# A change to a kernel

A Trainium2 kernel in raw Bass. Each change is traced through the code before it is run; then its result is given, and at the end why.

## The inputs

From the reference program:

~~~python
D_MODEL = 1024
BATCH = 1
SEQ = 512
DEPTH = 1
N_Q_HEADS = 16
N_KV_HEADS = 2
HEAD_DIM = 64
Q_PER_KV = N_Q_HEADS // N_KV_HEADS
WINDOW = 128
BLOCK = 128
ROPE_THETA = 500000.0
ROPE_DIM = HEAD_DIM // 4
ATTN_W = N_Q_HEADS * HEAD_DIM
KV_W = N_KV_HEADS * HEAD_DIM
CONV_CH = D_MODEL
CONV_WIDTH = 31
D_FF = 2816
PLE_DIM = 256
EPS = 1e-6
NEG_INF = -1e30
SPLIT_SIZES = (ATTN_W, KV_W, KV_W, 2 * CONV_CH, 2 * D_MODEL)
D_IN = sum(SPLIT_SIZES)
CHUNK = 64
MIX_WIDTH = D_MODEL
POOL_WIDTH = MIX_WIDTH // 2
POOL_WINDOWS = (2, 4, 8, 16)
POOL_GROUPS = len(POOL_WINDOWS)
POOL_GROUP_DIM = POOL_WIDTH // POOL_GROUPS
DN_WIDTH = MIX_WIDTH - POOL_WIDTH
DN_HEADS = 4
DN_HEAD_DIM = DN_WIDTH // DN_HEADS
CONV_K = 4
IN_COLS = POOL_WIDTH + 4 * DN_WIDTH + 2 * DN_HEADS
MEM_LEN = 256
XA_HEADS = 4
XA_HEAD_DIM = D_MODEL // XA_HEADS
D_FF_2 = 4 * D_MODEL
_drawn_inputs = setup_inputs
def setup_inputs(seed=0):
    out = dict(first_inputs(seed))
    for name, value in second_inputs(seed + 1).items():
        if name != "x":
            out[name + "_2"] = value
    return out
def setup_inputs(seed=0):
    import zlib
    import numpy as np
    out = dict(_drawn_inputs(seed))
    spreads = {}
    factors = {'q_norm': 8.0,
     'k_norm': 8.0,
     'sinks': 8.0,
     'dw_b': 4.417,
     'conv_ln_g': 2.899,
     'conv_ln_b': 8.0,
     'ffn2_norm': 2.922,
     'ple_gate_norm': 5.893,
     'a_log_2': 3.201,
     'dt_bias_2': 8.0,
     'dn_out_norm_g_2': 4.824,
     'norm_xattn_g_2': 8.0,
     'mem_norm_g_2': 8.0,
     'norm_mlp_g_2': 7.014}
    for name, (base, spread) in spreads.items():
        noise = np.random.default_rng([zlib.crc32(name.encode()), seed]).standard_normal(out[name].shape)
        drawn = base * np.exp(spread * noise) if base else spread * noise
        out[name] = __import__('jax').numpy.asarray(drawn.astype(out[name].dtype))
    for name, factor in factors.items():
        out[name] = (out[name] * factor).astype(out[name].dtype)
    return out
~~~

## The kernel

This version passes the check below. Parts that the changes do not touch are left out, as marked.

~~~python
import numpy as np
T, D = 512, 1024
EPS = 1e-6
NHEAD, NKV = 16, 2
DFF, DFF2, MEM = 2816, 4096, 256
DNH = 4
NEG = -1e30
def gain_layout():
    out, at = {}, 0
    for name, n in (("ffn1_norm", 8), ("mix_norm", 8), ("q_norm", 1), ("k_norm", 1), ("sinks", 16),
                    ("dw_w", 248), ("dw_b", 8), ("conv_ln_g", 8), ("conv_ln_b", 8), ("ffn2_norm", 8),
                    ("ple_norm", 8), ("ple_gate_norm", 8), ("norm_mix_g_2", 8), ("pool_scale_2", 4),
# ... lines 13 to 68 left out
    def tick(self, kind, *names, by=1):
        kind = f"{self.tag}_{kind}"
        self.count[kind] = self.count.get(kind, 0) + by
        for name in names:
            assert name not in self.book.new, name
            self.book.new[name] = kind, self.count[kind]
        return self.sem(kind), by
    def wait_ge(self, *name):
        if self.book.known is None:
            return
        kind, value = self.book.known[name]
        if self.met.get(kind, 0) < value:
            self.met[kind] = value
            self.e.wait_ge(self.sem(kind), value)
def build(nc, io, book, plan):
# ... lines 84 to 88 left out
    MUL, ADD, SUB = ALU.mult, ALU.add, ALU.subtract
    GL, GN = gain_layout()
    ctx = ExitStack()
    with ctx:
# ... lines 93 to 95 left out
        def at(name, off, shape, dt=F32):
            n = 2 if dt == BF16 else 4
            for s in shape[1:]:
                n *= s
            assert base + off + n <= limit, (name, base + off + n - limit)
            return nc.alloc_sbuf_tensor_at(name, shape, dt, offset=base + off)
# ... lines 102 to 109 left out
        RAWS, WS = 3, 3
        x = glob("x", [128, 8, T])
        Hh, Hl = glob("Hh", [128, 8, T], F32R), glob("Hl", [128, 8, T], F32R)
        raw = [glob(f"raw{i}", [128, 1024]) for i in range(RAWS)]
        whi = [glob(f"whi{i}", [128, 1024], F32R) for i in range(WS)]
        wlo = [glob(f"wlo{i}", [128, 1024], F32R) for i in range(WS)]
        scr = [glob(f"scr{i}", [128, T]) for i in range(6)]
        acc = glob("acc", [128, T])
        Rt = glob("Rt", [128, T])
        cg = glob("cg", [128, 260])
        gains = glob("gains", [128, GN])
        small = glob("small", [128, 512])
        CB = cursor[0]
        c1 = at("c1", CB, [128, 1152])
        maskB = at("maskB", CB + 4608, [128, 256], BF16)
        identB = at("identB", CB + 5120, [128, 128], BF16)
        c2 = at("c2", CB, [128, 1088])
        PB = CB + 5376
        ident, ones, epsc = cg[:, 0:128], cg[:, 128:256], cg[:, 256:257]
        perm, ropeC, ropeS = c1[:, 0:128], c1[:, 128:640], c1[:, 640:1152]
        inclT = c2[:, 0:128]
# ... lines 131 to 149 stand in the diff
        H2h, H2l = at("H2h", PB + 32768, [128, 8, T], F32R), at("H2l", PB + 49152, [128, 8, T], F32R)
        off = [PB]
# ... lines 152 to 186 left out
        def cols(name, n):
            if name not in small_at:
                small_at[name] = small_next[0]
                small_next[0] += n
                assert small_next[0] <= 512
            return small[:, small_at[name]:small_at[name] + n]
        def gcol(name, j=0, n=1):
            a = GL[name][0] + j
            return gains[:, a:a + n]
        out_r = io["out"].rearrange("(j p) t -> p j t", p=128)
        x_r = io["x"].rearrange("(j p) t -> p j t", p=128)
        make = lambda kind: ctx.enter_context(nc.semaphore(f"s_{kind}"))
        pieces, ends, held_by, bank_of, starts_at = [], {}, {}, {}, [0]
# ... lines 200 to 207 stand in the diff
            n = len(blocks[tag])
            out = [("up", 0)]
# ... lines 210 to 219 left out
        def tensor_program(pe):
            e = pe.e
            def take(key, pin=False):
                b = ring.pop(0)
                if not pin:
                    ring.append(b)
                bank_of[key] = b
                if b in held_by:
                    pe.wait_ge("free", held_by[b])
                held_by[b] = key
                return banks[b]
# ... lines 231 to 265 left out
            def spread(key, diag, nb=4, pin=False):
                b = take(("R", key), pin)
                pe.wait_ge("diag", key)
                e.matmul(b[:, 0:128 * nb], ones, diag[:, 0:128 * nb], start=True, stop=True).then_inc(*pe.tick("spread", ("spread", key)))
# ... lines 270 to 290 left out
            def gated(j, part):
                gemm(("ca" if part == 0 else "cb", j), "w_in", 0, 8, [(1280 + 1024 * part + 128 * j, 128)], Hh, Hl, "mix", pin=part == 0)
                if part:
                    ring.append(bank_of["ca", j])
# ... lines 295 to 302 left out
            ssq, ssk = take("ssq", pin=True), take("ssk", pin=True)
            pe.wait_ge("ld", "c1")
            def rope_stats(tile):
# ... lines 306 to 320 stand in the diff
                    for b in range(4):
                        ins = e.transpose(bv[:, 128 * b:128 * b + 128], scr[2][:, 128 * b:128 * b + 128], ident)
                    ins.then_inc(*pe.tick("turn", ("vt",)))
# ... lines 324 to 352 stand in the diff
                        for u in range(2):
                            o = 256 * par + 128 * u
                            ins = e.transpose(b[:, o:o + 128], P8[:, 4 * pr + 2 * u + par, 128 * kb:128 * kb + 128], ident)
                    ins.then_inc(*pe.tick("turn", ("tr", i, kb)))
            def pv(i):
                n, kv, pr = groups[i]
                b = take(("pv", i))
                todo = [(kb, par) for kb in range(1 if n == 0 else 0, 2) for par in range(2)]
                for a, (kb, par) in enumerate(todo):
                    pe.wait_ge("pt", i, kb)
# ... lines 363 to 402 stand in the diff
                gemm(("wo", j), "w_out", 0, 8, [(128 * j, 128)], moh, mol, "mo")
# ... lines 404 to 695 left out
        def sync_program(sp):
            e = sp.e
            before = {}
            def load(key, dst, src):
                e.dma_start(dst, src).then_inc(*sp.tick(f"ld_{key}", ("ld", key), by=16))
            def weights(upto):
                for i in range(before.get("at", 0), min(upto, len(plan))):
# ... lines 703 to 719 stand in the diff
            weights(ends["cp", 7] + 2)
            sp.wait_ge("lo", "mo", 7)
            load("p", pin[:, :, :], io["p"].rearrange("(j p) t -> p j t", p=128))
# ... lines 723 to 732 left out
        def scalar_program(act):
            e = act.e
            before = {}
            def weights(upto):
                for i in range(before.get("at", 0), min(upto, len(plan))):
                    n = plan[i]["n"]
                    act.wait_ge("raw", i)
                    if i >= WS:
                        act.wait_ge("piece", i - WS)
                    e.copy(whi[i % WS][:, 0:n], raw[i % RAWS][:, 0:n]).then_inc(*act.tick("whi", ("whi", i)))
# ... lines 743 to 748 stand in the diff
                if j >= 3:
                    act.wait_ge("sum", name, j - 2)
                d = acc[:, 0:n] if j == 0 else scr[3 + j % 2][:, 0:n]
                e.activation(d, src, AF.Square).then_inc(*act.tick("sq", ("sq", name, j)))
# ... lines 753 to 755 left out
            def deviation(key, n, scale, *frees):
                act.wait_ge("cols", key)
                e.activation(cols(("sd", key), n), ps(("cols", frees[0] if frees else key))[:, 0:n], AF.Sqrt, bias=epsc, scale=scale).then_inc(
                    *act.tick("sd", ("sd", key), ("free", ("cols", frees[0] if frees else key))))
# ... lines 760 to 773 left out
            def ffn(tag, name, prev, glu_, following):
                for what, b in ffn_order(tag):
                    for f in range(f0[tag][b], f0[tag][b] + blocks[tag][b]) if what == "up" else ():
                        after((tag, "u", f))
# ... lines 778 to 786 stand in the diff
            e.dma_start(gains[:, :], io["gains"]).then_inc(*act.tick("ld_gains", ("ld", "gains"), by=16))
            for j in range(3):
                e.dma_start(x[:, j, :], x_r[:, j, :]).then_inc(*act.tick(f"ld_x{j}", ("ld", f"x{j}"), by=16))
# ... lines 790 to 793 left out
                norm_tile("f1", "ffn1_norm", j, x[:, j, :], Hh)
# ... lines 795 to 802 left out
                norm_tile("mix", "mix_norm", j, x[:, j, :], Hh)
            ffn("f1", "f1", None, glu, to_mix)
            def sigmoid_gate(j):
                act.wait_ge("cb_r", j)
                s = scr[j % 3] if j < 4 else scr[3 + j % 2]
                e.activation(s[:, :], s[:, :], AF.Sigmoid).then_inc(*act.tick("sig", ("cb_s", j)))
# ... lines 809 to 819 left out
            def rope(tile):
                s, g = scr[3 + tile % 2], scr[tile % 2]
                act.wait_ge("gemm", ("rope", tile))
                if tile >= 2:
                    act.wait_ge("rope_ss", tile - 2)
# ... lines 825 to 837 stand in the diff
                    act.wait_ge("vt")
                    act.wait_ge("vp0")
                    act.wait_ge("r", "mix")
                    for b in range(4):
                        for par in range(2):
                            ins = e.activation(vp[:, b, :, par, 64 * par:64 * par + 64],
                                               ps("vt")[:, 128 * b:128 * b + 128].rearrange("p (h d) -> p h d", h=2), AF.Copy,
# ... lines 845 to 853 stand in the diff
                nm, sm, es, rd = (cols((w, i % 4), 4) for w in ("nm", "sm", "es", "rd"))
                fac = rq[:, 16:80].rearrange("p (b h) -> p b h", b=4)[:, n, 8 * kv + 4 * pr:8 * kv + 4 * pr + 4]
                P4 = P8[:, 4 * pr:4 * pr + 4, :]
# ... lines 857 to 859 left out
                for u in range(2):
                    for par in range(2):
                        h = 2 * u + par
                        b = ps(("sc", i, par))
                        ins = e.activation(P4[:, h, lo:256], b[:, 256 * u + lo:256 * u + 256], AF.Exp, bias=nm[:, h:h + 1],
                                           scale=fac[:, h:h + 1], accum_out=sm[:, h:h + 1])
                        if u == 1:
                            ins.then_inc(*act.tick("soft", ("free", ("sc", i, par)), *([("exp", i)] if par else [])))
                act.wait_ge("es", i)
# ... lines 869 to 877 stand in the diff
                    act.wait_ge("pv", i - 2)
                for kb in range(1 if n == 0 else 0, 2):
                    act.wait_ge("tr", i, kb)
                    e.copy(PT[:, kb, :, 2 * pr:2 * pr + 2, :], ps(("tr", i, kb))[:, :].rearrange("p (h a c) -> p h a c", h=2, a=2)).then_inc(
                        *act.tick("pt", ("pt", i, kb), ("free", ("tr", i, kb))))
            def pv(i):
                n, kv, pr = groups[i]
                j = 4 * kv + 2 * pr
# ... lines 886 to 905 stand in the diff
                if i + 2 < len(groups):
# ... lines 907 to 927 stand in the diff
            def ln_silu(j):
                act.wait_ge("ln", j)
                e.activation(upad[:, j, 32:544], upad[:, j, 32:544], AF.Silu, bias=gcol("conv_ln_b", j), scale=gcol("conv_ln_g", j)).then_inc(*act.tick("silu", ("c", j)))
# ... lines 931 to 943 stand in the diff
                act.wait_ge("lo", "c", 7)
                high(moh[:, j, :], scr[j % 3][:, :], "mo", j)
# ... lines 946 to 973 left out
                norm_tile("gate", "ple_gate_norm", j, x[:, j, :], H2h)
# ... lines 975 to 1016 left out
                e.activation(cols(("sd", key), 16), ps(("cols", key))[:, 0:16], AF.Sqrt, bias=epsc, scale=1.0).then_inc(
                    *act.tick("sd", ("sd", key), ("free", ("cols", key))))
# ... lines 1019 to 1267 left out
        def vector_program(dve):
            e = dve.e
            before = {}
            def weights(upto):
# ... lines 1272 to 1283 stand in the diff
                dve.wait_ge("hi", xn, k)
                e.tensor_tensor(dst, src, hi.bitcast(F32), SUB).then_inc(*dve.tick("lo", ("lo", xn, k), *more))
            def add_square(name, j, n=T):
                dve.wait_ge("sq", name, j)
                if j > 1:
                    dve.wait_ge("sum", name, j - 1)
                e.tensor_tensor(acc[:, 0:n], acc[:, 0:n], scr[3 + j % 2][:, 0:n], ADD).then_inc(*dve.tick("sum", ("sum", name, j)))
# ... lines 1291 to 1296 left out
            def reciprocal(key, n):
                dve.wait_ge("sd", key)
                e.reciprocal(cols(("r", key), n), cols(("sd", key), n)).then_inc(*dve.tick("r", ("r", key)))
                return cols(("r", key), n)
            def diagonal(key, c, d, *up):
                dve.wait_ge(*up)
                nb = c.shape[1]
                e.tensor_tensor(d[:, 0:128 * nb].rearrange("p (b c) -> p b c", b=nb), ident.unsqueeze(1).to_broadcast([128, nb, 128]),
                                c.unsqueeze(2).to_broadcast([128, nb, 128]), MUL).then_inc(*dve.tick("diag", ("diag", key)))
            def norm_R(name, n=4):
                diagonal(name, reciprocal(name, n), scr[5], "r", name)
            def times_R(out, src, kind, *names, n=T):
                return e.tensor_tensor(out, src, Rt[:, 0:n], MUL).then_inc(*dve.tick(kind, *names))
# ... lines 1310 to 1334 left out
                norm_tile("f1", "ffn1_norm", j, x[:, j, :], Hh, Hl)
                if j == 1:
                    weights(1)
            dve.wait_ge("ld", "cg")
            norm_R("f1")
# ... lines 1340 to 1348 stand in the diff
                        norm_tile("mix", "mix_norm", j, x[:, j, :], Hh, Hl)
            conv_at = [0]
            def conv(n):
                for at_ in range(conv_at[0], min(conv_at[0] + n, 248)):
                    j, k = at_ // 62 * 2 + at_ % 2, at_ % 62 // 2
                    a = cacc[j % 2][:, :]
                    src, wk = upad[:, j, 2 + k:2 + k + T], gcol("dw_w", 31 * j + k)
# ... lines 1356 to 1377 left out
                times_R(s[:, :], ps(("cb", j))[:, :], "gate", ("cb_r", j), ("free", ("cb", j)))
# ... lines 1379 to 1386 left out
                e.tensor_tensor(upad[:, j, 32:544], s[:, :], ps(("ca", j))[:, :], MUL).then_inc(*dve.tick("gate", ("cb_u", j), ("free", ("ca", j))))
# ... lines 1388 to 1394 left out
            for j in range(1, 4):
# ... lines 1396 to 1398 left out
                conv(5 if j > 2 else 0)
                gate(j)
# ... lines 1401 to 1411 stand in the diff
                e.tensor_tensor(r[:, :], ropeS, ps(("perm", tile))[:, :], MUL).then_inc(*dve.tick("rope", ("rope_r", tile), ("free", ("perm", tile))))
                e.tensor_tensor(g[:, :], g[:, :], ropeC, MUL).then_inc(*dve.tick("rope", ("rope_c", tile)))
                dve.wait_ge("rope_c", tile)
                e.tensor_tensor(dst, g[:, :], r[:, :], ADD).then_inc(*dve.tick("rope", ("rope", tile)))
            def head_norm(key, ss):
                c, n = c4[key]
                rb = cols(("r", "mix"), 4).unsqueeze(2).to_broadcast([128, 4, n])
                e.tensor_tensor(c, rb, ps(ss)[:, 0:4 * n].rearrange("p (b h) -> p b h", b=4), MUL).then_inc(*dve.tick("head", ("hd0", key), ("free", ss)))
                dve.wait_ge("hd0", key)
                e.tensor_tensor(c, c, rb, MUL).then_inc(*dve.tick("head", ("hd_ss", key)))
                dve.wait_ge("hd_sd", key)
                at_ = {"k": 0, "q": 16}[key]
# ... lines 1424 to 1449 stand in the diff
            e.tensor_scalar(q4, q4, 0.125, None, MUL).then_inc(*dve.tick("head", ("q8",)))
            e.tensor_scalar(nsinks, gcol("sinks", 0, 16), -1.0, None, MUL).then_inc(*dve.tick("head", ("nsinks",)))
            def soft(i):
                n, kv, pr = groups[i]
# ... lines 1454 to 1460 stand in the diff
                    dve.wait_ge("q8")
# ... lines 1462 to 1466 left out
                e.tensor_tensor(mx, mx, q4[:, n, h0:h0 + 4], MUL).then_inc(*dve.tick("soft", ("mx2", i)))
                dve.wait_ge("mx2", i)
                e.scalar_tensor_tensor(out=nm, in0=mx, scalar=-1.0, in1=nsinks[:, h0:h0 + 4], op0=MUL, op1=ALU.min).then_inc(*dve.tick("soft", ("nm", i)))
                dve.wait_ge("nm", i)
                e.tensor_tensor(es, nm, gcol("sinks", h0, 4), ADD).then_inc(*dve.tick("soft", ("es", i)))
                conv(5)
                dve.wait_ge("exp", i)
                dve.wait_ge("sink", i)
# ... lines 1475 to 1484 stand in the diff
                names = [("free", ("pv", i))] + [("lo", "ao", j + a) for a in range(2) if n == 3] + [("ao", i)]
# ... lines 1486 to 1562 stand in the diff
                dve.wait_ge("gemm", ("cp", j))
                dve.wait_ge("gb_s", j)
                e.tensor_tensor(s[:, :], sgb[:, j, :], ps(("cp", j))[:, :], MUL).then_inc(*dve.tick("merge", ("m0", j), ("free", ("cp", j))))
# ... lines 1566 to 1611 left out
                        norm_tile("gate", "ple_gate_norm", j, x[:, j, :], H2h, H2l)
# ... lines 1613 to 1621 left out
                e.tensor_tensor(s[:, :], s[:, :], eb[:, j, :], MUL).then_inc(*dve.tick("gate", ("pg_e", j)))
# ... lines 1623 to 1894 left out
                e.tensor_tensor(Ydl[:, :, sl], s3, Ydh[:, :, sl].bitcast(F32), SUB).then_inc(*dve.tick("lo", ("ydl", c), *names))
# ... lines 1896 to 1901 left out
                    ins = e.tensor_copy(nxt[:, :, :], ps(("kv", c))[:, :].rearrange("p (h c) -> p h c", h=4))
# ... lines 1903 to 1907 left out
                                                     in1=ps(("kv", c))[:, 128 * h:128 * h + 128], op0=MUL, op1=ADD)
# ... lines 1909 to 2036 left out
            for j in range(8):
                xj = x[:, j, :]
                e.scalar_tensor_tensor(out=xj, in0=xj, scalar=gcol("final_norm_g_2", j), in1=ps(("R", "last"))[:, :], op0=MUL, op1=MUL).then_inc(
                    *dve.tick("out", ("out", j)))
        def pool_program(pool):
# ... lines 2042 to 2047 stand in the diff
            e.memset(qkv[:, :, 0:4], 0.0).then_inc(*pool.tick("zero", ("qkv0",)))
# ... lines 2049 to 2053 left out
        if plan is None:
            plan = pieces
# ... lines 2056 to 2071 left out
    io = {n: nc.dram_tensor(f"in_{n}", a, mybir.dt.float32, kind="ExternalInput").ap() for n, a in arrays.items()}
# ... lines 2073 to 2092 left out
        elif n in ("dt_bias_2", "a_log_2"):
# ... lines 2094 to 2099 left out
    plan = build(nc, declare(nc, {**shapes, "w": (1 << 27,)}), first, None)
    weights = {n: a[n].reshape(-1, a[n].shape[-1]) for n in {c["name"] for c in plan}}
# ... lines 2102 to 2105 left out
        piece = got[0] if len(got) == 1 else np.concatenate(got, axis=1)
# ... lines 2107 to 2113 left out
~~~

## The check

Each version is built for the chip and then run in the instruction-level simulator with its race detector on. The run must end, and the outputs must be finite and agree with the reference within bounds. A version can fail by a data race, a semaphore race, a deadlock, NaN or inf, wrong values, a read of memory that it has not written, or a refusal by the build. The simulator fills memory that was never written with NaN and refuses most reads of bytes that still belong to an earlier tile.

## Change 1, to the kernel above

~~~diff
--- before.py
+++ after.py
@@ -131,19 +131,24 @@
         banks = [ctx.enter_context(nc.psum_tensor(f"ps{i}", [128, T], F32)) for i in range(8)]
         A_hi = {t: [at(f"{t}Ah{i}", PB + 32768 * i, [128, 8, T], F32R) for i in range(2)] for t in ("f1", "f2", "f3")}
         A_lo = {t: [at(f"{t}Al{i}", PB + 32768 * i + 16384, [128, 8, T], F32R) for i in range(2)] for t in ("f1", "f2", "f3")}
-        aoh, aol = at("aoh", PB, [128, 8, T], F32R), at("aol", PB + 16384, [128, 8, T], F32R)
+        aol, mg = at("aol", PB, [128, 8, T], F32R), at("mg", PB + 16384, [128, 8, T])
         upad = at("upad", PB + 32768, [128, 8, 544])
         cacc = [at(f"cacc{i}", PB + 50176 + 2048 * i, [128, T]) for i in range(2)]
         QB = PB + 54272
-        q = at("q", QB, [128, 8, T])
+        q, aoh = at("q", QB, [128, 8, T]), at("aoh", QB, [128, 8, T], F32R)
         kd = at("kd", QB + 16384, [128, 2, T])
         vp = at("vp", QB + 20480, [128, 4, 2, 2, 128])
         P8 = at("P8", QB + 28672, [128, 8, 256])
         PT = at("PT", QB + 36864, [128, 2, 2, 4, 128])
+        kr = at("kr", QB + 36864, [128, T])
         rq = at("rq", QB + 45056, [128, 160])
-        mg = at("mg", PB + 67328, [128, 8, T])
-        sgb = at("sgb", PB + 83712, [128, 8, T])
-        moh, mol = at("moh", PB + 32768, [128, 8, T], F32R), at("mol", PB + 49152, [128, 8, T], F32R)
+        sgb = at("sgb", PB + 70656, [128, 8, T])
+        moh, mol = at("moh", PB + 32768, [128, 8, T], F32R), at("mol", PB + 16384, [128, 8, T], F32R)
+        raw2 = [at(f"raw2{i}", PB + 65536 + 4096 * i, [128, 1024]) for i in range(2)]
+        hi2 = at("hi2", PB + 73728, [128, 1024], F32R)
+        lo2 = [at(f"lo2{i}", PB + 77824 + 4096 * i, [128, 1024], F32R) for i in range(2)]
+        early = ("w_in", "attn_proj", "conv_proj", "w_out")
+        lo_d = nc.dram_tensor("low_parts", (66 * 131072,), F32).ap()
         pin = at("pin", PB + 67328, [128, 2, T])
         ph, pl = at("ph", PB + 71424, [128, 2, T], F32R), at("pl", PB + 75520, [128, 2, T], F32R)
         eb = at("eb", PB + 79616, [128, 8, T])
@@ -200,8 +205,15 @@
         ring = list(range(8))
         blocks = {"f1": (8, 8, 6), "f2": (8, 8, 6), "f3": (8, 8, 8, 8)}
         f0 = {t: [sum(b[:i]) for i in range(len(b))] for t, b in blocks.items()}
-        fill = [(4, 1), (5, 0), (5, 1), (6, 0), (6, 1), (7, 0), (7, 1)]
+        fill = [(w, j) for j in range(4, 8) for w in ("ca", "cb")] + [("ga", j) for j in range(8)]
         groups = [(n, kv, pr) for n in range(4) for kv in range(2) for pr in range(2)]
+        def is_early(i):
+            return plan[i]["name"] in early
+        def early_pieces():
+            return [i for i in range(len(plan)) if is_early(i)]
+        def early_at(i):
+            a = 131072 * (i - early_pieces()[0])
+            return lo_d[a:a + 131072].rearrange("(p f) -> p f", p=128)
         def ps(key):
             return banks[bank_of[key]]
         def ffn_order(tag):
@@ -306,15 +318,14 @@
                 s, g = scr[3 + tile % 2], scr[tile % 2]
                 pe.wait_ge("rope_sq", tile)
                 for b in range(4):
-                    into = ssk[:, 4 * b + 2 * tile:4 * b + 2 * tile + 2] if tile < 2 else ssq[:, 16 * b + 2 * tile - 4:16 * b + 2 * tile - 2]
+                    into = ssk[:, 2 * b:2 * b + 2] if tile == 0 else ssq[:, 16 * b + 2 * tile - 2:16 * b + 2 * tile]
                     ins = e.matmul(into, s[:, 128 * b:128 * b + 128], cg[:, 257:259], start=True, stop=True)
                 ins.then_inc(*pe.tick("sums", ("rope_ss", tile)))
                 b2 = take(("perm", tile))
                 pe.wait_ge("rope_g", tile)
                 e.matmul(b2[:, :], perm, g[:, :], start=True, stop=True).then_inc(*pe.tick("perm", ("perm", tile)))
-            for tile in range(10):
-                c = [(1024 + 64 * tile, 64), (1024 + 64 * tile, 64)] if tile < 2 else [(128 * (tile - 2), 128)]
-                gemm(("rope", tile), "w_in", 0, 8, c, Hh, Hl, "mix")
+            for tile in range(9):
+                gemm(("rope", tile), "w_in", 0, 8, [(128 * (tile - 1) if tile else 1024, 128)], Hh, Hl, "mix")
                 if tile == 0:
                     bv = take("vt")
                     pe.wait_ge("v")
@@ -324,29 +335,40 @@
                 if tile:
                     rope_stats(tile - 1)
                 if tile == 4:
-                    spread(("k", 0), scr[5])
-                    spread(("k", 1), scr[2])
-            gated(4, 0)
-            rope_stats(9)
+                    for kv in range(2):
+                        spread(("k", kv), scr[5] if kv == 0 else scr[2])
+                        b = take(("kr", kv))
+                        pe.wait_ge("rope", 0)
+                        for half in range(2):
+                            ins = e.matmul(b[64 * half:64 * half + 64, :], cg[:, 64 * kv:64 * kv + 64], kr[:, :], start=True, stop=True)
+                        ins.then_inc(*pe.tick("perm", ("kr", kv)))
+            def filler(what, j):
+                if what == "ga":
+                    gemm(("ga", j), "w_in", 0, 8, [(3328 + 128 * j, 128)], Hh, Hl, "mix")
+                else:
+                    gated(j, what == "cb")
+            filler(*fill[0])
+            rope_stats(8)
             ring.extend([bank_of["ssq"], bank_of["ssk"]])
             def scores(i):
                 n, kv, pr = groups[i]
                 lo = 128 if n == 0 else 0
                 two = [take(("sc", i, 0)), take(("sc", i, 1))]
+                pe.wait_ge("maskB")
                 pe.wait_ge("kd", kv)
-                pe.wait_ge("maskB")
                 for u in range(2):
-                    pe.wait_ge("rope", 2 + kv * 4 + 2 * pr + u)
+                    pe.wait_ge("rope", 1 + kv * 4 + 2 * pr + u)
+                for par in range(2):
+                    e.matmul(two[par][:, :].rearrange("p (u k) -> p u k", u=2)[:, :, lo:256], identB[:, :],
+                             maskB[:, lo:256].unsqueeze(1).to_broadcast([128, 2, 256 - lo]), start=True, stop=False)
+                for u in range(2):
                     for par in range(2):
-                        o = two[par][:, 256 * u + lo:256 * u + 256]
-                        e.matmul(o, q[64 * par:64 * par + 64, kv * 4 + 2 * pr + u, 128 * n:128 * n + 128],
-                                 kd[64 * par:64 * par + 64, kv, 128 * (n - 1) + lo:128 * (n + 1)], start=True, stop=False)
-                        ins = e.matmul(o, identB[:, :], maskB[:, lo:256], start=False, stop=True)
+                        ins = e.matmul(two[par][:, 256 * u + lo:256 * u + 256], q[64 * par:64 * par + 64, kv * 4 + 2 * pr + u, 128 * n:128 * n + 128],
+                                       kd[64 * par:64 * par + 64, kv, 128 * (n - 1) + lo:128 * (n + 1)], start=False, stop=u == 1)
                 ins.then_inc(*pe.tick("scores", ("sc", i)))
             def turn(i):
                 n, kv, pr = groups[i]
-                pe.wait_ge("pr_v", i)
-                pe.wait_ge("pr_a", i)
+                pe.wait_ge("pr", i)
                 for kb in range(1 if n == 0 else 0, 2):
                     b = take(("tr", i, kb))
                     for par in range(2):
@@ -363,40 +385,38 @@
                     ins = e.matmul(b[:, 0:256], vp[:, n - 1 + kb, kv, par, :], PT[:, kb, par, 2 * pr:2 * pr + 2, :].rearrange("p a c -> p (a c)"),
                                    start=a == 0, stop=a == len(todo) - 1)
                 ins.then_inc(*pe.tick("pv", ("pv", i)))
-            more = list(fill)
-            gated(*more.pop(0))
+            filler(*fill[1])
             scores(0)
             scores(1)
-            gated(*more.pop(0))
             pe.wait_ge("vp")
             for i in range(len(groups)):
-                if more and i in (0, 2, 4, 8, 12):
-                    gated(*more.pop(0))
+                if i + 2 < len(groups):
+                    filler(*fill[i + 2])
                 turn(i)
                 if i:
                     pv(i - 1)
                 if i + 2 < len(groups):
                     scores(i + 2)
             pv(len(groups) - 1)
-            def gate_a(j, hooks=()):
-                gemm(("ga", j), "w_in", 0, 8, [(3328 + 128 * j, 128)], Hh, Hl, "mix")
-                if j == 5:
+            def gate_b(j):
+                gemm(("gb", j), "w_in", 0, 8, [(4352 + 128 * j, 128)], Hh, Hl, "mix")
+            gate_b(0)
+            for j in range(8):
+                gemm(("ap", j), "attn_proj", 0, 8, [(128 * j, 128)], aoh, aol, "ao")
+                if j == 1:
                     take(("cols", "ln"))
                     pe.wait_ge("conv_sum")
                     columns("ln", acc, ps(("cols", "ln")))
-                gemm(("ap", j), "attn_proj", 0, 8, [(128 * j, 128)], aoh, aol, "ao")
-                if j == 5:
+                if j == 2:
                     spread("ln_mu", scr[5])
-            for j in range(8):
-                gate_a(j)
-            for j in range(8):
-                gemm(("gb", j), "w_in", 0, 8, [(4352 + 128 * j, 128)], Hh, Hl, "mix")
-                if j == 0:
+                if j == 6:
                     b = take(("cols", "lnv"))
                     pe.wait_ge("sum", "lnv", 7)
                     columns("lnv", acc, b)
-                if j == 1:
+                if j == 7:
                     spread("ln_r", scr[5])
+            for j in range(1, 8):
+                gate_b(j)
             for j in range(8):
                 gemm(("cp", j), "conv_proj", 0, 8, [(128 * j, 128)], aoh, aol, "c")
             for j in range(8):
@@ -703,17 +723,38 @@
                     c, r = plan[i], i % RAWS
                     if i >= RAWS:
                         sp.wait_ge("whi", i - RAWS)
-                        sp.wait_ge("wlo", i - RAWS)
+                        if not is_early(i - RAWS):
+                            sp.wait_ge("wlo", i - RAWS)
                     n = c["n"]
                     src = io["w"][c["at"]:c["at"] + 128 * n].rearrange("(p f) -> p f", p=128)
                     e.dma_start(raw[r][:, 0:n], src).then_inc(*sp.tick(f"raw{r}", ("raw", i), by=16))
+                    if is_early(i):
+                        sp.wait_ge("kept", i)
+                        sp.wait_ge("piece", i - WS)
+                        e.dma_start(wlo[i % WS][:, 0:n].bitcast(F32), early_at(i)).then_inc(*sp.tick(f"lo{i % WS}", ("wlo", i), by=16))
                     before["at"] = i + 1
+            def keep(m):
+                i = early_pieces()[m]
+                sp.wait_ge("lo2", m)
+                e.dma_start(early_at(i), lo2[m % 2][:, :].bitcast(F32)).then_inc(*sp.tick(f"kept{m % 2}", ("kept", i), by=16))
+            def make_early():
+                for m, i in enumerate(early_pieces()):
+                    weights(m + 4)
+                    if m >= 2:
+                        sp.wait_ge("hi2", m - 2)
+                        keep(m - 2)
+                    c = plan[i]
+                    src = io["w"][c["at"]:c["at"] + 131072].rearrange("(p f) -> p f", p=128)
+                    e.dma_start(raw2[m % 2][:, :], src).then_inc(*sp.tick(f"raw2{m % 2}", ("raw2", m), by=16))
+                keep(m - 1)
+                keep(m)
             weights(1)
             for j in range(3, 8):
                 load(f"x{j}", x[:, j, :], x_r[:, j, :])
             load("cg", cg[:, :], io["cg"])
             weights(3)
             load("c1", c1[:, :], io["c1"])
+            make_early()
             weights(ends[last_down("f1")] + 2)
             sp.wait_ge("gemm", last_down("f1"))
             load("mask", P8[:, 0, :], io["mask"])
@@ -743,6 +784,13 @@
                     before["at"] = i + 1
             def after(key):
                 weights(ends[key] + 2)
+            def make_early(n):
+                for m in range(before.get("early", 0), min(before.get("early", 0) + n, len(early_pieces()))):
+                    act.wait_ge("raw2", m)
+                    if m:
+                        act.wait_ge("lo2", m - 1)
+                    e.copy(hi2[:, :], raw2[m % 2][:, :]).then_inc(*act.tick("hi2", ("hi2", m)))
+                    before["early"] = m + 1
             def high(dst, src, xn, k, *more):
                 e.copy(dst, src).then_inc(*act.tick("hi", ("hi", xn, k), *more))
             def squares(name, j, src, n=T):
@@ -778,9 +826,13 @@
                         if f == 0:
                             deviation(name, 4, 1.0 / D)
                             norm_R(name, prev)
+                        if tag == "f1":
+                            make_early(2)
                         glu_(tag, f)
                     for j in range(8) if what == "down" else ():
                         after((tag, "d", b, j))
+                        if tag == "f1":
+                            make_early(1)
                         if b == len(blocks[tag]) - 1:
                             act.wait_ge("x", tag, b, j)
                             following(j)
@@ -825,13 +877,13 @@
                 e.activation(s[:, :], ps(("rope", tile))[:, :], AF.Square).then_inc(*act.tick("rope_sq", ("rope_sq", tile)))
                 if tile >= 2:
                     act.wait_ge("rope", tile - 2)
-                e.activation(g[:, :], ps(("rope", tile))[:, :], AF.Copy, scale=gcol("k_norm" if tile < 2 else "q_norm")).then_inc(
+                e.activation(g[:, :], ps(("rope", tile))[:, :], AF.Copy, scale=gcol("q_norm" if tile else "k_norm")).then_inc(
                     *act.tick("rope_g", ("rope_g", tile), ("free", ("rope", tile))))
             def head_deviation(key, n, at_):
                 c = rq[:, at_:at_ + 4 * n]
                 act.wait_ge("hd_ss", key)
                 e.activation(c, c, AF.Sqrt, bias=epsc, scale=1.0 / 64).then_inc(*act.tick("sd", ("hd_sd", key)))
-            for tile in range(10):
+            for tile in range(9):
                 after(("rope", tile))
                 rope(tile)
                 if tile == 0:
@@ -845,9 +897,7 @@
                                                scale=cols(("r", "mix"), 4)[:, b:b + 1])
                     ins.then_inc(*act.tick("v", ("vp",), ("free", "vt")))
                 if tile == 2:
-                    head_deviation("k", 4, 0)
-            after(("ca", 4))
-            head_deviation("q", 16, 16)
+                    head_deviation("k", 2, 0)
             def soft(i):
                 n, kv, pr = groups[i]
                 lo = 128 if n == 0 else 0
@@ -869,9 +919,9 @@
                 e.activation(es, es, AF.Exp).then_inc(*act.tick("soft", ("sink", i)))
                 act.wait_ge("rd", i)
                 act.wait_ge("exp", i)
-                for h in range(2, 4):
+                for h in range(4):
                     ins = e.activation(P4[:, h, lo:256], P4[:, h, lo:256], AF.Copy, scale=rd[:, h:h + 1])
-                ins.then_inc(*act.tick("soft", ("pr_a", i)))
+                ins.then_inc(*act.tick("soft", ("pr", i)))
             def turn(i):
                 n, kv, pr = groups[i]
                 if i >= 2:
@@ -886,20 +936,18 @@
                 act.wait_ge("pv", i)
                 names = [("ao_hi", i)] + [("hi", "ao", j + a) for a in range(2) if n == 3]
                 e.copy(aoh[:, j:j + 2, 128 * n:128 * n + 128], ps(("pv", i))[:, 0:256].rearrange("p (j c) -> p j c", j=2)).then_inc(*act.tick("hi", *names))
-            more = list(fill)
-            nxt = more.pop(0)
-            after(("cb", nxt[0]))
-            sigmoid_gate(4)
+            def filler(what, j):
+                after((what, j))
+                if what == "cb":
+                    sigmoid_gate(j)
+            filler(*fill[0])
+            head_deviation("q", 16, 16)
+            filler(*fill[1])
             soft(0)
             soft(1)
-            nxt = more.pop(0)
-            after(("ca", nxt[0]))
             for i in range(len(groups)):
-                if more and i in (0, 2, 4, 8, 12):
-                    j, part = more.pop(0)
-                    after(("cb" if part else "ca", j))
-                    if part:
-                        sigmoid_gate(j)
+                if i + 2 < len(groups):
+                    filler(*fill[i + 2])
                 turn(i)
                 if i:
                     pv(i - 1)
@@ -907,21 +955,8 @@
                     soft(i + 2)
             pv(len(groups) - 1)
             def gate_a(j):
-                s = scr[j % 3]
                 act.wait_ge("ga_r", j)
-                e.activation(s[:, :], s[:, :], AF.Sigmoid).then_inc(*act.tick("sig", ("ga_s", j)))
-            for j in range(8):
-                after(("ap", j))
-                gate_a(j)
-                if j == 5:
-                    act.wait_ge("cols", "ln")
-                    e.activation(cols("mu", 4), ps(("cols", "ln"))[:, 0:4], AF.Copy, scale=1.0 / D).then_inc(*act.tick("sd", ("mu",), ("free", ("cols", "ln"))))
-                if j >= 6:
-                    for i in range(4 * (j - 6), 4 * (j - 6) + 4):
-                        act.wait_ge("xc", i)
-                        if i == 0:
-                            act.wait_ge("cols", "ln")
-                        squares("lnv", i, upad[:, i, 32:544])
+                e.activation(mg[:, j, :], mg[:, j, :], AF.Sigmoid).then_inc(*act.tick("sig", ("ga_s", j)))
             def gate_b(j):
                 act.wait_ge("gb_r", j)
                 e.activation(sgb[:, j, :], sgb[:, j, :], AF.Sigmoid).then_inc(*act.tick("sig", ("gb_s", j)))
@@ -931,13 +966,29 @@
                 act.wait_ge("gemm", ("ap", 7))
                 act.wait_ge("c", j)
                 high(aoh[:, j, :], upad[:, j, 32:544], "c", j)
-            for j in range(8):
+            for j in range(4):
+                gate_a(j)
+            after(("gb", 0))
+            for j in range(4, 8):
+                gate_a(j)
+            for j in range(8):
+                after(("ap", j))
+                if j == 1:
+                    act.wait_ge("cols", "ln")
+                    e.activation(cols("mu", 4), ps(("cols", "ln"))[:, 0:4], AF.Copy, scale=1.0 / D).then_inc(*act.tick("sd", ("mu",), ("free", ("cols", "ln"))))
+                if 2 <= j < 6:
+                    for i in (2 * j - 4, 2 * j - 3):
+                        act.wait_ge("xc", i)
+                        squares("lnv", i, upad[:, i, 32:544])
+                if j == 6:
+                    deviation("lnv", 4, 1.0 / D)
+            for j in range(1, 8):
                 after(("gb", j))
+                ln_silu(j - 1)
+            after(("cp", 0))
+            ln_silu(7)
+            for j in range(8):
                 gate_b(j)
-                if j == 0:
-                    deviation("lnv", 4, 1.0 / D)
-                for i in {2: [0], 3: [1], 4: [2], 5: [3], 6: [4, 5], 7: [6, 7]}.get(j, []):
-                    ln_silu(i)
             for j in range(8):
                 after(("cp", j))
                 act.wait_ge("m", j)
@@ -1272,12 +1323,21 @@
                 for i in range(before.get("at", 0), min(upto, len(plan))):
                     n = plan[i]["n"]
                     h, src = whi[i % WS][:, 0:n], raw[i % RAWS][:, 0:n]
-                    dve.wait_ge("raw", i)
-                    dve.wait_ge("whi", i)
-                    if i >= WS:
-                        dve.wait_ge("piece", i - WS)
-                    e.tensor_tensor(wlo[i % WS][:, 0:n], src, h.bitcast(F32), SUB).then_inc(*dve.tick("wlo", ("wlo", i)))
+                    if not is_early(i):
+                        dve.wait_ge("raw", i)
+                        dve.wait_ge("whi", i)
+                        if i >= WS:
+                            dve.wait_ge("piece", i - WS)
+                        e.tensor_tensor(wlo[i % WS][:, 0:n], src, h.bitcast(F32), SUB).then_inc(*dve.tick("wlo", ("wlo", i)))
                     before["at"] = i + 1
+            def make_early(n):
+                for m in range(before.get("early", 0), min(before.get("early", 0) + n, len(early_pieces()))):
+                    dve.wait_ge("raw2", m)
+                    dve.wait_ge("hi2", m)
+                    if m >= 2:
+                        dve.wait_ge("kept", early_pieces()[m - 2])
+                    e.tensor_tensor(lo2[m % 2][:, :], raw2[m % 2][:, :], hi2[:, :].bitcast(F32), SUB).then_inc(*dve.tick("lo2", ("lo2", m)))
+                    before["early"] = m + 1
             def after(key):
                 weights(ends[key] + 2)
             def low(dst, src, hi, xn, k, *more):
@@ -1340,9 +1400,11 @@
             for what, b in ffn_order("f1"):
                 for f in range(f0["f1"][b], f0["f1"][b] + blocks["f1"][b]) if what == "up" else ():
                     after(("f1", "u", f))
+                    make_early(2)
                     glu("f1", f, final=f == 21)
                 for j in range(8) if what == "down" else ():
                     after(("f1", "d", b, j))
+                    make_early(1)
                     add_down("f1", b, j, 0.5)
                     if b == 2:
                         dve.wait_ge("x", "f1", 2, j)
@@ -1401,11 +1463,12 @@
             after("v")
             conv(5)
             dve.wait_ge("ld", "c1")
-            c4 = {"k": (rq[:, 0:16].rearrange("p (b h) -> p b h", b=4), 4), "q": (rq[:, 16:80].rearrange("p (b h) -> p b h", b=4), 16)}
+            dve.wait_ge("kept", early_pieces()[-1])
+            c4 = {"k": (rq[:, 0:8].rearrange("p (b h) -> p b h", b=4), 2), "q": (rq[:, 16:80].rearrange("p (b h) -> p b h", b=4), 16)}
             nsinks = rq[:, 80:96]
             def rope(tile):
                 g, r = scr[tile % 2], scr[2]
-                dst = kd[:, tile, :] if tile < 2 else q[:, tile - 2, :]
+                dst = q[:, tile - 1, :] if tile else kr[:, :]
                 dve.wait_ge("perm", tile)
                 if tile == 0:
                     dve.wait_ge("vt")
@@ -1424,26 +1487,36 @@
                 e.reciprocal(rq[:, at_:at_ + 4 * n], rq[:, at_:at_ + 4 * n]).then_inc(*dve.tick("head", ("hd1", key)))
                 dve.wait_ge("hd1", key)
                 e.tensor_tensor(c, c, rb, MUL).then_inc(*dve.tick("head", ("hd", key)))
-            for tile in range(10):
+            for tile in range(9):
                 after(("rope", tile))
-                conv(5)
+                conv(6)
                 if tile:
                     rope(tile - 1)
                 if tile == 2:
-                    dve.wait_ge("rope_ss", 1)
+                    dve.wait_ge("rope_ss", 0)
                     head_norm("k", "ssk")
                 if tile == 4:
                     diagonal(("k", 0), c4["k"][0][:, :, 0], scr[5], "hd", "k")
-                    diagonal(("k", 1), c4["k"][0][:, :, 2], scr[2], "rope", 3)
+                    diagonal(("k", 1), c4["k"][0][:, :, 1], scr[2], "rope", 3)
                 if tile == 5:
                     for kv in range(2):
                         dve.wait_ge("spread", ("k", kv))
+                        dve.wait_ge("kr", kv)
+                        e.tensor_copy(kd[:, kv, :], ps(("kr", kv))[:, :]).then_inc(*dve.tick("head", ("kd0", kv), ("free", ("kr", kv))))
+                        dve.wait_ge("kd0", kv)
                         e.tensor_tensor(kd[:, kv, :], kd[:, kv, :], ps(("R", ("k", kv)))[:, :], MUL).then_inc(
                             *dve.tick("head", ("kd", kv), ("free", ("R", ("k", kv)))))
-            after(("ca", 4))
-            conv(5)
-            rope(9)
-            dve.wait_ge("rope_ss", 9)
+            def filler(what, j):
+                after((what, j))
+                conv(5)
+                if what == "cb":
+                    gate(j)
+                elif what == "ga":
+                    dve.wait_ge("gemm", ("ga", j))
+                    times_R(mg[:, j, :], ps(("ga", j))[:, :], "gate", ("ga_r", j), ("free", ("ga", j)))
+            filler(*fill[0])
+            rope(8)
+            dve.wait_ge("rope_ss", 8)
             head_norm("q", "ssq")
             q4 = c4["q"][0]
             dve.wait_ge("hd", "q")
@@ -1454,7 +1527,6 @@
                 lo = 128 if n == 0 else 0
                 mx, nm, sm, es, rd = (cols((w, i % 4), 4) for w in ("mx", "nm", "sm", "es", "rd"))
                 h0 = 8 * kv + 4 * pr
-                P4 = P8[:, 4 * pr:4 * pr + 4, :]
                 m2 = mx.rearrange("p (u a) -> p u a", a=2)
                 dve.wait_ge("sc", i)
                 if i == 0:
@@ -1475,10 +1547,6 @@
                 e.tensor_tensor(sm, sm, es, ADD).then_inc(*dve.tick("soft", ("den", i)))
                 dve.wait_ge("den", i)
                 e.reciprocal(rd, sm).then_inc(*dve.tick("soft", ("rd", i)))
-                dve.wait_ge("rd", i)
-                for h in range(2):
-                    ins = e.tensor_scalar(P4[:, h, lo:256], P4[:, h, lo:256], rd[:, h:h + 1], None, MUL)
-                ins.then_inc(*dve.tick("soft", ("pr_v", i)))
             def pv(i):
                 n, kv, pr = groups[i]
                 j, sl = 4 * kv + 2 * pr, slice(128 * n, 128 * n + 128)
@@ -1486,77 +1554,67 @@
                 dve.wait_ge("ao_hi", i)
                 e.tensor_tensor(aol[:, j:j + 2, sl], ps(("pv", i))[:, 0:256].rearrange("p (j c) -> p j c", j=2), aoh[:, j:j + 2, sl].bitcast(F32), SUB).then_inc(
                     *dve.tick("lo", *names))
-            more = list(fill)
-            j, part = more.pop(0)
-            after(("cb", j))
-            conv(5)
-            gate(4)
+            filler(*fill[1])
             soft(0)
             soft(1)
-            j, part = more.pop(0)
-            after(("ca", j))
-            conv(5)
             for i in range(len(groups)):
-                if more and i in (0, 2, 4, 8, 12):
-                    j, part = more.pop(0)
-                    after(("cb" if part else "ca", j))
-                    conv(5)
-                    if part:
-                        gate(j)
+                if i + 2 < len(groups):
+                    filler(*fill[i + 2])
                 if i:
                     pv(i - 1)
                 if i + 2 < len(groups):
                     soft(i + 2)
             pv(len(groups) - 1)
             def gate_a(j):
-                s = scr[j % 3]
-                dve.wait_ge("gemm", ("ga", j))
-                times_R(s[:, :], ps(("ga", j))[:, :], "gate", ("ga_r", j), ("free", ("ga", j)))
-                conv(3)
                 dve.wait_ge("ga_s", j)
                 dve.wait_ge("gemm", ("ap", j))
-                e.tensor_tensor(mg[:, j, :], s[:, :], ps(("ap", j))[:, :], MUL).then_inc(*dve.tick("gate", ("mg", j), ("free", ("ap", j))))
+                e.tensor_tensor(mg[:, j, :], mg[:, j, :], ps(("ap", j))[:, :], MUL).then_inc(*dve.tick("gate", ("mg", j), ("free", ("ap", j))))
             mu_bank = lambda: ps(("R", "ln_mu"))[:, :]
             def center(j):
                 dve.wait_ge("spread", "ln_mu")
                 dve.wait_ge("conv_sum")
+                if j == 0:
+                    dve.wait_ge("cols", "ln")
                 names = [("xc", j)] + ([("free", ("R", "ln_mu"))] if j == 7 else [])
                 e.tensor_tensor(upad[:, j, 32:544], upad[:, j, 32:544], mu_bank(), SUB).then_inc(*dve.tick("ln", *names))
-            for j in range(8):
-                after(("ga", j))
-                if j < 5:
-                    conv(5)
-                after(("ap", j))
-                if j < 5:
-                    conv(5)
-                gate_a(j)
-                if j == 4:
-                    conv(248)
-                if j == 5:
-                    diagonal("ln_mu", cols("mu", 4), scr[5], "mu")
-                if j >= 6:
-                    for i in range(4 * (j - 6), 4 * (j - 6) + 4):
-                        center(i)
-                        if i:
-                            add_square("lnv", i)
             def gate_b(j):
                 names = [("gb_r", j), ("free", ("gb", j))] + ([("R_done", "mix")] if j == 7 else [])
                 dve.wait_ge("gemm", ("gb", j))
                 times_R(sgb[:, j, :], ps(("gb", j))[:, :], "gate", *names)
-            def ln_silu(j):
+            def ln_r(j):
                 u = upad[:, j, 32:544]
                 dve.wait_ge("spread", "ln_r")
                 names = [("ln", j)] + ([("free", ("R", "ln_r"))] if j == 7 else [])
                 e.tensor_tensor(u, u, ps(("R", "ln_r"))[:, :], MUL).then_inc(*dve.tick("ln", *names))
+            def ln_low(j):
                 dve.wait_ge("gemm", ("ap", 7))
-                low(aol[:, j, :], u, aoh[:, j, :], "c", j)
-            for j in range(8):
+                low(aol[:, j, :], upad[:, j, 32:544], aoh[:, j, :], "c", j)
+            after(("gb", 0))
+            gate_b(0)
+            conv(248)
+            for j in range(8):
+                after(("ap", j))
+                gate_a(j)
+                if j == 1:
+                    diagonal("ln_mu", cols("mu", 4), scr[5], "mu")
+                if 2 <= j < 6:
+                    for i in (2 * j - 4, 2 * j - 3):
+                        center(i)
+                        if i:
+                            add_square("lnv", i)
+                if j == 6:
+                    diagonal("ln_r", reciprocal("lnv", 4), scr[5], "r", "lnv")
+            for j in range(1, 8):
                 after(("gb", j))
                 gate_b(j)
-                if j == 0:
-                    diagonal("ln_r", reciprocal("lnv", 4), scr[5], "r", "lnv")
-                for i in {2: [0], 3: [1], 4: [2], 5: [3], 6: [4, 5], 7: [6, 7]}.get(j, []):
-                    ln_silu(i)
+                ln_r(j - 1)
+                if j == 7:
+                    ln_r(7)
+                if j > 1:
+                    ln_low(j - 2)
+            after(("cp", 0))
+            ln_low(6)
+            ln_low(7)
             for j in range(8):
                 s = scr[j % 3]
                 after(("cp", j))
@@ -2042,6 +2100,7 @@
             e = pool.e
             pool.wait_ge("gemm", last_down("f1"))
             e.memset(upad[:, :, 0:32], 0.0).then_inc(*pool.tick("zero", ("up0",)))
+            pool.wait_ge("kept", early_pieces()[-1])
             e.memset(vp[:, :, :, :, :], 0.0).then_inc(*pool.tick("zero", ("vp0",)))
             pool.wait_ge("gemm", ("pg", 7))
             pool.wait_ge("x", "pg", 7)
~~~

### Trace

1. The diff in order.
 - Layout: `aol`, `mg`, `aoh` (on `q`), `sgb` and `mol` move; `kr`, `raw2`, `hi2`, `lo2` and DRAM `lo_d` are new.
 - `fill` becomes 16 gemms; `early_pieces` and `early_at` appear.
 - PE: one k rope tile, `kr` replication, mask-first scores, one `pr` wait, `ga` as fillers, `gb 0` before `ap`.
 - SP: early `wlo` by DMA, `keep`, `make_early`.
 - ACT and DVE: `make_early`, fillers, softmax scaling on ACT only, new layer-norm order.
 - Pool: a `kept` wait before `vp`.

2. Offsets from PB in bytes: `aol` 0–16384, `mg` 16384–32768, `upad` 32768–50176, `cacc` to 54272, `q`/`aoh` 54272–70656, `kd` to 74752, `vp` 74752–82944, `P8` 82944–91136, `PT` 91136–99328 with `kr` in its first 2048, `rq` from 99328. New: `raw2` 65536–73728, `hi2` 73728–77824, `lo20` 77824–81920, `lo21` 81920–86016. The f1 buffers end at 65536, so staging during f1 clears them. The top does not grow.

3. Piece counts. f1 has 22 up tiles of two pieces and 24 down pieces: 68. Early ones: `w_in` 42 (v, 16 gates, 9 rope, 8 ga, 8 gb) plus 24, which is 66 and equals `lo_d`'s 66. ACT and DVE call `make_early` for 44 + 24 = 68 ≥ 66. The sizes agree.

4. Does SP hang in `make_early`? At m=0 it loads raw up to piece 3, needing whi 0 and wlo 0, which ACT and DVE convert in `weights` before their own m=0. At m=65, `weights(69)` meets piece 68: `sp.wait_ge("kept", i)` is m=0, long issued, and `piece` 65 needs conversions made at the last block's j=3. DVE asks for `raw2` 65 only at j=5, so PE reaches piece 65 without it. No cycle shows.

5. Slot reuse. `raw2[m%2]` is refilled after `hi2` m-2 and, inside `keep`, `lo2` m-2, its two readers. `hi2` is rewritten after `lo2` m-1. `lo2[m%2]` is rewritten after `kept` m-2. Each semaphore `kept0`, `kept1` has one DMA in flight, because lo2 m+2 waits for kept m. All closed within the loop.

6. Early `wlo`: its DMA waits for `piece` i-WS and takes semaphore `lo{i%3}`; PE waits by name. DVE skips early pieces, and dropping the `wlo` wait for raw is sound because DVE no longer reads that raw. Both DMA ends are F32 views, so no cast is asked of the SP queue.

7. What reuses the staging bytes after f1? SP runs `keep(64)`, `keep(65)`, `weights(ends[last_down("f1")] + 2)`, then `sp.wait_ge("gemm", last_down("f1"))` and `load("mask", P8[:, 0, :], io["mask"])`. The mask covers 82944–83968. `keep(65)` reads `lo2[1]`, 81920–86016. Those bytes overlap wholly.

8. Is `keep(65)` complete before the mask is issued? SP's waits in between: for piece 69, `whi` 66, `wlo` 66, `kept` for m=1 (kept1 at 16 only), and `piece` 66. The gemm wait covers f1's last down, whose weights are not early and never touch `kept`. DVE's `lo2` 65 waited for kept 63, not 65. Apart from SP's own later wait in `weights`, only DVE and Pool wait for `kept` of `early_pieces()[-1]`, and neither wait feeds the gemm that SP waits for. The mask's write is therefore issued with no wait on the earlier DMA's read.

9. Could the shared SP queue order them? The Trainium skill's DMA page says descriptors start in order but are pipelined, that nothing orders DMAs across the 16 engines, and that the completion semaphore is the ordering an author has. It does guarantee that an earlier descriptor has finished reading when a later one on the same queue of one engine completes, but that speaks of completion, not of the later write's start, and only per engine. The pair is unordered by semaphore.

10. Second place: Pool waits `kept` for piece 133, m=65, on kept1, and then memsets `vp`, 74752–82944. That covers `lo20`, whose last reader `keep(64)` counts on kept0. kept1 at its full value says nothing of kept0 by name; the DMA page says completion is not FIFO per issuing engine. The same wait does cover the slice of `lo21` below 82944. So `keep(64)` against the memset is a second pair resting on queue order alone.

11. `kd`, `q`, `kr`: DVE waits `kept` 65 before rope. The bytes under `q` and `kd` are raw2, whose readers ACT (`hi2`) and DVE (`lo2`) are ordered before it. `kr` lies at 91136, above staging. `kr` under `PT`: ACT writes PT after `tr`, later on PE than the `kr` matmuls. Closed.

12. `aoh` on `q`: `pv(i)` writes rows 4kv+2pr and the next, columns 128n, exactly what `scores(i)` read; ACT waits `pv` i, after those scores. i=0 and i=15 (n=3, rows 6,7) both hold.

13. Scores: the mask matmul starts each bank over both u ranges, then two q·k matmuls add to it with `start=False`. The first write sets the bits everywhere that is later added. Values are unchanged. `ssk` uses 2b to 2b+2 and head_norm reads 8 columns; `ssq` begins at 2·1-2=0. The k replication picks identity columns 64kv for both halves, right.

14. Layer norm order: `cols ln` is awaited by ACT at j=1 before squares overwrite `acc`; `spread ln_mu` follows `ap 2` and DVE centres at j=2; sum 7 is done at j=5 and PE reads at j=6; `ln_low` 6 and 7 precede the `cp` gemms' need. `sgb` 0 over `kd` waits gemm `gb 0`, behind the last scores and pv on PE. `mol` over `mg` follows DVE's own merge reads. Closed.

15. Weighing: arithmetic, slots and waits close throughout. What remains is the handover at the end of staging: the mask write over `lo21` while `keep(65)` reads it, and the `vp` memset over `lo20` while `keep(64)` reads it. Neither has a semaphore; both lean on SP queue order, and the race is met first at the mask if the detector gives no credit for that order. The forecast is a data race, with a pass possible if same-queue DMAs count as ordered.

Verdict before the run: it fails with a data race (chance of passing: 42 in 100).

### Result

The version passed the check. It also gave the right result on a Trainium2 chip.

## Why change 1 passed

A near version failed with a data race:

~~~text
PsumBankConflict: PSUM bank conflict (core 0): PE WRITE(ps5) and the earlier DVE READ(ps5) both use PSUM bank 5, partitions 0-31, and nothing orders them: the earlier instruction is DVE instruction #784 and engine PE is only synchronized with DVE instructions through #781.
Prior Instruction I-16682 : DVE TensorTensor out=[dt.float32@upad_90_set+2752:[[4352, 128], [1, 512]]] in=[dt.float32@upad_90_set+2752:[[4352, 128], [1, 512]], dt.float32@ps5_set:[[512, 128], [1, 512]]] op=AluOpType.mult  update:S[s_dve_ln]++1
[cut]
~~~

From that version to this one:

~~~diff
--- before.py
+++ after.py
@@ -878,5 +878,5 @@
                 if tile >= 2:
                     act.wait_ge("rope", tile - 2)
-                e.activation(g[:, :], ps(("rope", tile))[:, :], AF.Copy, scale=gcol("k_norm" if tile < 2 else "q_norm")).then_inc(
+                e.activation(g[:, :], ps(("rope", tile))[:, :], AF.Copy, scale=gcol("q_norm" if tile else "k_norm")).then_inc(
                     *act.tick("rope_g", ("rope_g", tile), ("free", ("rope", tile))))
             def head_deviation(key, n, at_):
@@ -1609,5 +1609,5 @@
                 gate_b(j)
                 ln_r(j - 1)
-                if j == 1:
+                if j == 7:
                     ln_r(7)
                 if j > 1:
~~~

The place where the near version broke is the release of the bank that holds `("R", "ln_r")`. All eight `ln_r` multiplies read it, but only `ln_r(7)` ticks `("free", ("R", "ln_r"))`, and PE's `take` reuses a bank after `pe.wait_ge("free", held_by[b])`. The release is sound only if `ln_r(7)` is the last reader. `if j == 7:` puts it directly after `ln_r(6)`.

The near version had `if j == 1:`, so the release came after `ln_r(0)` and before `ln_r(1)` to `ln_r(6)`. Its message shows a DVE multiply reading ps5 with output at `upad+2752`. Since 2752 = 5·544 + 32, that is `ln_r(5)`, DVE #784. PE was synchronized only through #781 when it wrote bank 5. The deciding rule comes from code and message: the release must follow every read. The other line that differs only picks the gain for tile 1, now a q tile, and has no part in this message.

The trace's two suspected pairs also stand in the passing version. For `keep(64)` under the `vp` memset, the DMA page helps: both DMAs span 128 partitions on one queue, and a later descriptor's completion on an engine means earlier ones there have finished reading. The full `kept` count of `keep(65)` therefore covers it. For the mask load over `lo2[1]`, no printed semaphore wait orders the pair. They share the SP queue and likely the engine per partition, and within one ring, one queue of one DMA engine, a later packet's write comes after an earlier packet's read. The check accepted it and the chip run was right.

The trace in hindsight. Step 8 is true: no printed semaphore stands between `keep(65)` and `load("mask", P8[:, 0, :], io["mask"])`. Step 9 is wrong where it leaves out the later write's start: within one ring that write comes after the earlier read. Step 15 went wrong: it forecast that the check would report this pair as a data race, and it said that `keep(64)` against the memset has no semaphore, though Pool waits for the full count of `keep(65)`.

Step 10 is false in its reasoning. "completion is not FIFO per issuing engine" is illustrated on the page by a later k = 1 DMA after a k = 16 one; here both use all 16 engines, so the full count of `keep(65)` implies that `keep(64)` has finished reading.

Step 14 closed the layer norm without visiting `ln_r`. The printed `names = [("ln", j)] + ([("free", ("R", "ln_r"))] if j == 7 else [])` beside `if j == 7:` was the place to order the release against seven other reads. Step 11 also omits that `kd` overlaps the first 1024 bytes of `hi2`.

To carry over. When a change reorders a loop whose one special trip releases a PSUM bank, check that this trip is issued after every other read of the bank. When an overwrite waits for the full count of the later of two DMAs of equal 128-partition spread on one queue, apply the DMA page's finished-reading guarantee to the earlier one before calling the overwrite unordered.
